# A change to a kernel

A Trainium2 kernel in Tile. Each change is traced through the code before it is run; then its result is given, and at the end why.

## The inputs

From the reference program:

~~~python
D_MODEL = 1024
BATCH = 1
SEQ = 1024
DEPTH = 2
DEC_BATCH = 1
DEC_SEQ = 64
PAST_LEN = 512
CHUNK = 64
Q_BLOCK = 128
N_EVEN = (DEPTH + 1) // 2
N_ODD = DEPTH // 2
EPS = 1e-6
SB_HEADS = 8
SB_DIM = 64
SB_WIDTH = SB_HEADS * SB_DIM
HG_HEADS = 4
HG_DK = 128
HG_DV = 128
HG_KW = HG_HEADS * HG_DK
HG_VW = HG_HEADS * HG_DV
EVEN_SPLITS = (SB_WIDTH, 2 * SB_WIDTH, 3 * SB_WIDTH, 3 * SB_WIDTH + HG_KW,
               3 * SB_WIDTH + 2 * HG_KW, 3 * SB_WIDTH + 2 * HG_KW + HG_VW)
EVEN_IN = 3 * SB_WIDTH + 2 * HG_KW + 2 * HG_VW
EVEN_OUT = SB_WIDTH + HG_VW
LRU_WIDTH = D_MODEL
LRU_BLOCKS = 8
LRU_BLK = LRU_WIDTH // LRU_BLOCKS
CONV_W = 4
C_SCALE = 8.0
D_FF = -(-8 * D_MODEL // (3 * 256)) * 256
N_MOD = 6
kernel_name = "hybrid_stickbreak_hgrn2_rglru_stream_step"
f32 = jnp.float32
~~~

The reference program's inputs, by name, type and shape:

~~~text
x_prompt: float32 [1, 1024, 1024]
x_sample: float32 [1, 64, 1024]
cache_sb_k: float32 [1, 1, 512, 8, 64]
cache_sb_v: float32 [1, 1, 512, 8, 64]
state_hgrn: float32 [1, 1, 4, 128, 128]
state_conv: float32 [1, 1, 3, 1024]
state_lru: float32 [1, 1, 1024]
c_prompt: float32 [1, 1024]
c_sample: float32 [1, 1024]
norm_mix: float32 [2, 1024]
norm_ffn: float32 [2, 1024]
w_ada: float32 [2, 1024, 6144]
b_ada: float32 [2, 6144]
w_in_even: float32 [1, 1024, 3584]
w_out_even: float32 [1, 1024, 1024]
hg_gnorm: float32 [1, 512]
hg_lb_logits: float32 [3, 512]
w_in_odd: float32 [1, 1024, 2048]
conv_w: float32 [1, 4, 1024]
conv_b: float32 [1, 1024]
lru_wa: float32 [1, 8, 128, 128]
lru_ba: float32 [1, 1024]
lru_wx: float32 [1, 8, 128, 128]
lru_bx: float32 [1, 1024]
lru_lambda: float32 [1, 1024]
w_out_odd: float32 [1, 1024, 1024]
ffn_wg: float32 [2, 1024, 2816]
ffn_wu: float32 [2, 1024, 2816]
ffn_wd: float32 [2, 2816, 1024]
final_norm: float32 [1024]
~~~

## The kernel

This version passes the check below. Parts that the changes do not touch are left out, as marked.

~~~python
from contextlib import ExitStack
import numpy as np
import concourse.bass as bass
import concourse.tile as tile
from concourse import mybir
from concourse._compat import with_exitstack
F32 = mybir.dt.float32
F32R = mybir.dt.float32r
U8 = mybir.dt.uint8
AF = mybir.ActivationFunctionType
ALU = mybir.AluOpType
P = 128
NP_ = 1024
NS = 64
NT = NP_ + NS
KD = 8
FF = 22
EPS = 1e-6
CH = [(0, 384), (384, 384), (768, 320)]
RNG = [[(0, 384, 0)], [(384, 384, 0)], [(768, 256, 0), (1024, 64, 1)]]
LEVELS = (1, 2, 4, 8, 16, 32)
SOON = 4000
V_NORM, V_LB, V_GN, V_CW, V_CB, V_BA, V_BX, V_LAM, V_BADA, V_H0, V_CV, V_END = (
    0, 40, 52, 56, 88, 96, 104, 112, 120, 216, 224, 248)
@with_exitstack
def hybrid_encoder(ctx: ExitStack, tc: tile.TileContext, I, O):
    nc = tc.nc
    V, S, G, PE = nc.vector, nc.scalar, nc.gpsimd, nc.tensor
    dma = nc.sync.dma_start
    const = ctx.enter_context(tc.tile_pool(name="const", bufs=1))
    unit = ctx.enter_context(tc.tile_pool(name="unit", bufs=8))
    wp = ctx.enter_context(tc.tile_pool(name="wp", bufs=2))
    psum = ctx.enter_context(tc.tile_pool(name="psum", bufs=2, space=bass.MemoryType.PSUM))
    dram = ctx.enter_context(tc.tile_pool(name="dram", bufs=1, space=bass.MemoryType.DRAM))
    def phase_pool(name):
        return tc.tile_pool(name=name, bufs=1, reuse_waits="tile")
    def soon():
        return tc.high_priority(offset=SOON)
    def bank(tag):
        return psum.tile([P, 512], F32, name="ps_" + tag, tag=tag, bufs={"mm": 2, "z": 2, "t": 2, "o": 2}[tag])
    def u(tag, dt=F32, name=None):
        return unit.tile([P, NT], dt, name=name or "u" + tag, tag="u" + tag)
    def split(src, hi, lo, lo_eng=None):
        S.copy(hi, src)
        (lo_eng or G).tensor_sub(lo, src, hi.bitcast(F32))
    def raw_tile():
        return wp.tile([P, 1024], F32, name="w_raw", tag="w_raw")
    def load_w(src, pool=None, tag="w"):
        pool = pool or wp
        raw = raw_tile()
        dma(raw, src)
        hi = pool.tile([P, 1024], F32R, name="w_hi", tag=tag + "_hi", bufs=2)
        lo = pool.tile([P, 1024], F32R, name="w_lo", tag=tag + "_lo", bufs=2)
        with soon():
            split(raw, hi, lo)
        return hi, lo
    def passes(w, h, k):
        hi, lo = w
        return ((hi, h[0][k]), (hi, h[1][k]), (lo, h[0][k]))
    def gemm_chunk(w, h, consume, ci, ks):
        c0, n = CH[ci]
        ps = bank("mm")
        last = 3 * len(ks) - 1
        i = 0
        for k in ks:
            for a, b in passes(w, h, k):
                PE.matmul(ps[:, :n], a[:, k * P:(k + 1) * P], b[:, c0:c0 + n], start=(i == 0), stop=(i == last))
                i += 1
        with soon():
            consume(ci, c0, n, ps[:, :n])
    def gemm(w, h, consume, ks=range(KD)):
        for ci in range(3):
            gemm_chunk(w, h, consume, ci, ks)
    def gemm_group(blocks, h):
        for ci in range(3):
            for w, consume in blocks:
                gemm_chunk(w, h, consume, ci, range(KD))
    vec = const.tile([P, V_END], F32, name="vec")
    c_sb = const.tile([P, KD, 2], F32, name="c_sb")
    ident = const.tile([P, P], F32, name="ident")
    masks = const.tile([P, 6, P], U8, name="masks")
    causal = const.tile([P, P], F32, name="causal")
    strict = const.tile([P, P], F32, name="strict")
    ones = const.tile([P, P], F32, name="ones")
    eps = const.tile([P, 1], F32, name="eps")
    sc = const.tile([P, KD, 2], F32, name="sc")
    mods = [const.tile([P, 48, 2], F32, name=f"mods{l}") for l in range(2)]
    scale = [[const.tile([P, KD, 2], F32, name=f"scale{l}{i}") for i in range(2)] for l in range(2)]
    dma(c_sb, I["cT"])
    dma(vec, I["vecs"])
    G.memset(ones, 1.0)
    G.memset(eps, EPS)
    S.activation(sc, c_sb, AF.Sigmoid)
    V.tensor_mul(sc, sc, c_sb)
    def load_consts():
        dma(ident, I["ident"])
        dma(causal, I["causal"])
        dma(strict, I["strict"])
        mraw = raw_tile()
        dma(mraw[:, :768], I["masks"])
        V.tensor_copy(masks.rearrange("p a b -> p (a b)"), mraw[:, :768])
    def mod(l, i):
        return mods[l][:, i * KD:(i + 1) * KD, :]
    def finish_mods(l, i, j0=0, j1=KD):
        m = mods[l][:, i * KD + j0:i * KD + j1, :]
        b = vec[:, V_BADA + l * 48 + i * KD + j0:V_BADA + l * 48 + i * KD + j1]
        V.tensor_add(m, m, b.unsqueeze(2).to_broadcast([P, j1 - j0, 2]))
        if i in (2, 5):
            V.tensor_scalar_add(m, m, 1.0)
        if i in (1, 4):
            w = i // 3
            g = vec[:, V_NORM + (2 * l + w) * KD + j0:V_NORM + (2 * l + w) * KD + j1]
            V.scalar_tensor_tensor(scale[l][w][:, j0:j1, :], m, 1.0, g.unsqueeze(2).to_broadcast([P, j1 - j0, 2]),
                                   ALU.add, ALU.mult)
    def mods_pe(t):
        raw = raw_tile()
        dma(raw, I["ada0"][t])
        ps = bank("o")
        for k in range(KD):
            PE.matmul(ps[:, :2], raw[:, k * P:(k + 1) * P], sc[:, k, :], start=(k == 0), stop=(k == KD - 1))
        V.tensor_copy(mods[0][:, t, :], ps[:, :2])
    def load_cbc(pool, tag, v0, k0, nk):
        t = pool.tile([P, 2, nk], F32, name="cbc", tag=tag)
        dma(t, I["cT2"][:, k0:k0 + nk].partition_broadcast(P))
        for v in range(2):
            sg = raw_tile()
            S.activation(sg[:, :nk], t[:, v, :], AF.Sigmoid)
            V.tensor_mul(t[:, v, :], t[:, v, :], sg[:, :nk])
        return t
    def mods_dve(dst, row, cb, junk, k0, nk):
        raw = raw_tile()
        dma(raw[:, :nk], I["adaT"][row][:, k0:k0 + nk])
        for v in range(2):
            V.scalar_tensor_tensor(junk(), raw[:, :nk], 1.0, cb[:, v, :], ALU.mult, ALU.mult,
                                   accum_out=dst[:, v:v + 1])
    def slots(pool, tag, bufs, n, per, width=384):
        box = []
        def get():
            i = len(box) % (n * per)
            if len(box) < n * per and i % per == 0:
                get.tiles.append(pool.tile([P, per, width], F32, name="ntmp", tag=tag, bufs=bufs))
            box.append(0)
            return get.tiles[i // per][:, i % per, :]
        get.tiles = []
        return get
    def norm_stats(ci, x, tmp):
        c0, n = CH[ci]
        accs = [tmp()[:, :n], tmp()[:, :n]]
        for k in range(KD):
            xs = x[k][:, c0:c0 + n]
            e = 1 if k in (1, 4, 7) else 0
            if k < 2:
                S.activation(accs[e], xs, AF.Square)
            else:
                sq = tmp()[:, :n]
                S.activation(sq, xs, AF.Square)
                (G if e else V).tensor_add(accs[e], accs[e], sq)
        ps = bank("o")
        for e in range(2):
            PE.matmul(ps[:, :n], ones, accs[e], start=(e == 0), stop=(e == 1))
        rs = tmp()[:, :n]
        S.activation(rs, ps[:, :n], AF.Sqrt, bias=eps, scale=1.0 / 1024)
        V.reciprocal(rs, rs)
        return rs
    def norm_apply(ci, k, x, rs, l, w, h, tmp):
        c0, n = CH[ci]
        v = tmp()[:, :n]
        V.tensor_mul(v, x[k][:, c0:c0 + n], rs)
        for r0, rn, b in RNG[ci]:
            o = r0 - c0
            V.tensor_scalar(v[:, o:o + rn], v[:, o:o + rn], scale[l][w][:, k, b:b + 1],
                            mods[l][:, (3 * w) * KD + k, b:b + 1], ALU.mult, ALU.add)
        split(v, h[0][k][:, c0:c0 + n], h[1][k][:, c0:c0 + n])
    def new_h(hi_tag, lo_tag):
        return [u(hi_tag, F32R, "h_hi") for _ in range(KD)], [u(lo_tag, F32R, "h_lo") for _ in range(KD)]
    def norm_into(l, w, hi_tag, lo_tag, x, tmp):
        box = []
        def after(ci):
            if not box:
                box.append(new_h(hi_tag, lo_tag))
            rs = norm_stats(ci, x, tmp)
            for k in range(KD):
                norm_apply(ci, k, x, rs, l, w, box[0], tmp)
        return box, after
    def project(ws, hs, x, gate, after=None):
        nk = len(ws)
        for ci, (c0, n) in enumerate(CH):
            for m in range(KD):
                ps = bank("z" if m % 2 else "t")
                i = 0
                for (whi, wlo), (hhi, hlo) in zip(ws, hs):
                    for a, b in ((whi, hhi), (whi, hlo), (wlo, hhi)):
                        PE.matmul(ps[:, :n], a[:, m * P:(m + 1) * P], b[:, c0:c0 + n],
                                  start=(i == 0), stop=(i == 3 * nk - 1))
                        i += 1
                with soon():
                    for r0, rn, b in RNG[ci]:
                        V.scalar_tensor_tensor(x[m][:, r0:r0 + rn], ps[:, r0 - c0:r0 - c0 + rn], gate[:, m, b:b + 1],
                                               x[m][:, r0:r0 + rn], ALU.mult, ALU.add)
            if after is not None:
                after(ci)
    def ffn(l, x, h, fp, after, extra=None):
        pend = []
        def down(fs, aft=None):
            ws = [load_w(I["wd"][l, f], fp, "wd") for f, _ in fs]
            project(ws, [hh for _, hh in fs], x, mod(l, 5), aft)
        def gate_up(f, wx=None):
            sg = {}
            hid = [None, None]
            def gate_c(ci, c0, n, ps):
                sg[ci] = fp.tile([P, 384], F32, name="sg", bufs=6 if f < 2 else 6)
                S.activation(sg[ci][:, :n], ps, AF.Silu)
            def up_c(ci, c0, n, ps):
                if hid[0] is None:
                    hid[:] = [fp.tile([P, NT], F32R, name="hid_hi", bufs=3), fp.tile([P, NT], F32R, name="hid_lo", bufs=3)]
                t = sg[ci][:, :n]
                V.tensor_mul(t, t, ps)
                split(t, hid[0][:, c0:c0 + n], hid[1][:, c0:c0 + n], V)
            pool, tag = (fp, "wd") if wx else (None, "w")
            wg = load_w(I["wg"][l, f], pool, tag)
            wu = load_w(I["wu"][l, f], pool, tag)
            return [(wg, gate_c), (wu, up_c)], (f, hid)
        b0, p0 = gate_up(0)
        b1, p1 = gate_up(1, True)
        gemm_group(b0 + b1, h)
        pend += [p0, p1]
        for f in range(2, FF):
            blocks, p = gate_up(f)
            for w, consume in blocks:
                gemm(w, h, consume)
            pend.append(p)
            if len(pend) == 3:
                down(pend[:2])
                pend = pend[2:]
            if extra:
                extra(f)
        down(pend, after)
    o_dram = dram.tile([KD, P, NT], F32, name="o_dram")
    wi = I["w_in_even"]
    with phase_pool("mix") as mp:
        def sm(shape, name, dt=F32):
            return mp.tile(shape, dt, name=name, tag="sm", bufs=5)
        ntmp = lambda: sm([P, 384], "ntmp")
        btmp = slots(mp, "W", 4, 3, 5)
        x = [u("A", name="x") for _ in range(KD)]
        for c0, n in CH:
            for k in range(KD):
                dma(x[k][:, c0:c0 + n], I["xT"][:, k, c0:c0 + n])
        rs = [norm_stats(ci, x, ntmp) for ci in range(3)]
        h = new_h("B", "C")
        first = [wi[4], wi[8]]
        ws = []
        banks = {}
        for k in range(KD):
# ... lines 255 to 258 left out
            for ci in range(3):
                norm_apply(ci, k, x, rs[ci], 0, 0, h, btmp)
            if k == 0:
                ws = [load_w(s_) for s_ in first]
                for bi in range(2):
                    for ci in range(3):
                        banks[bi, ci] = bank(("mm", "mm", "t", "z", "z", "t")[3 * bi + ci])
            for bi in range(2):
                for ci, (c0, n) in enumerate(CH):
                    for i, (a, b) in enumerate(passes(ws[bi], h, k)):
                        PE.matmul(banks[bi, ci][:, :n], a[:, k * P:(k + 1) * P], b[:, c0:c0 + n],
                                  start=(k == 0 and i == 0), stop=(k == KD - 1 and i == 2))
        load_consts()
        def copy_to(dst):
            def c(ci, c0, n, ps):
                S.copy(dst[:, c0:c0 + n], ps)
            return c
        def attn_in(pr):
            kf, vf, qf = (u("A", name=nm) for nm in ("kf", "vf", "qf"))
            if pr == 0:
                for bi, t in enumerate((kf, vf)):
                    for ci, (c0, n) in enumerate(CH):
                        copy_to(t)(ci, c0, n, banks[bi, ci][:, :n])
            else:
                gemm(load_w(wi[4 + pr]), h, copy_to(kf))
                gemm(load_w(wi[8 + pr]), h, copy_to(vf))
            gemm(load_w(wi[pr]), h, copy_to(qf))
            dma(O["kT"][:, pr, :], kf)
            dma(O["vT"][:, pr, :], vf)
            return kf, vf, qf
        def pcopy(dst, src):
            G.tensor_scalar(dst, src, 1.0, 0.0, ALU.mult, ALU.add)
        def attn(pr, kf, vf, qf):
            for hh in range(2):
                r = 64 * hh
                ck = sm([P, 512], "ck")
                dma(ck[r:r + 64], I["ckT"][r:r + 64, pr, :])
                cv = sm([P, 4, 64], "cv")
                dma(cv, I["cv"][:, :, pr * P + r:pr * P + r + 64])
                ks = mp.tile([P, 1600], F32R, name="ks", tag="kv", bufs=3)
                for d0, src in ((0, kf[:, :1024]), (1024, ck), (1536, kf[:, 1024:])):
                    d1 = d0 + src.shape[1]
                    pcopy(ks[r:r + 64, d0:d1], src[r:r + 64])
                    G.tensor_sub(ks[64 - r:128 - r, d0:d1], src[r:r + 64], ks[r:r + 64, d0:d1].bitcast(F32))
                vs = mp.tile([P, 13, 2, 64], F32R, name="vs", tag="kv", bufs=3)
                S.copy(vs[:, 8:12, 0, :], cv)
                V.tensor_sub(vs[:, 8:12, 1, :], cv, vs[:, 8:12, 0, :].bitcast(F32))
                for tg in range(3):
                    ps = bank("t").rearrange("p (a b) -> p a b", a=4)
                    nt = 4 if tg < 2 else 1
                    rows = P if tg < 2 else 64
                    for a in range(nt):
                        c0 = (tg * 4 + a) * P
                        PE.transpose(ps[:rows, a, :], vf[:, c0:c0 + rows], ident)
                    d0 = tg * 4 if tg < 2 else 12
                    src = ps[:rows, 0:nt, r:r + 64]
                    S.copy(vs[:rows, d0:d0 + nt, 0, :], src)
                    V.tensor_sub(vs[:rows, d0:d0 + nt, 1, :], src, vs[:rows, d0:d0 + nt, 0, :].bitcast(F32))
                for g in range(5):
                    attn_block(pr, r, g, qf, ks, vs)
        def attn_block(pr, r, g, qf, ks, vs):
            q0 = 256 * g
            nq = 256 if g < 4 else 64
            M = P if g < 4 else 64
            qs = sm([P, 2, 256], "qs", F32R)
            for rr in (r, 64 - r):
                pcopy(qs[rr:rr + 64, 0, :nq], qf[r:r + 64, q0:q0 + nq])
            for rr in (r, 64 - r):
                G.tensor_sub(qs[rr:rr + 64, 1, :nq], qf[r:r + 64, q0:q0 + nq], qs[r:r + 64, 0, :nq].bitcast(F32))
            subs = []
            for s in range(2 if g < 4 else 1):
                nk = (2 * g + s + 1) * P if g < 4 else 576
                k0 = 0 if g < 4 else 1024
                W = mp.tile([P, 2, 1024], F32, name="W", tag="W", bufs=4)
                for b0 in range(0, nk, 512):
                    bn = min(512, nk - b0)
                    z = bank("z")
                    for j in range(2):
                        PE.matmul(z[:M, :bn], qs[:, j, s * P:s * P + M], ks[:, k0 + b0:k0 + b0 + bn],
                                  start=(j == 0), stop=(j == 1))
                    S.activation(W[:M, 0, b0:b0 + bn], z[:M, :bn], AF.Sigmoid, scale=-0.125)
# ... lines 340 to 342 left out
                V.tensor_tensor_scan(om[:, d:nk][:, ::-1], om[:, d:nk][:, ::-1], causal[:M, :M][:, ::-1],
                                     1.0, ALU.mult, ALU.max)
                G.tensor_mul(be[:, d:nk], be[:, d:nk], strict[:M, :M])
                if d:
                    V.tensor_tensor_scan(om[:, 0:d][:, ::-1], om[:, 0:d][:, ::-1], om[:, 0:d][:, ::-1],
                                         om[:, d:d + 1], ALU.mult, ALU.bypass)
                V.tensor_mul(be[:, 0:nk - 1], be[:, 0:nk - 1], om[:, 1:nk])
                subs.append(be)
            po = bank("o")
            if g < 4:
                tiles = [(kt, 256 if kt <= 2 * g else 128) for kt in range(2 * g + 2)]
                for t0 in range(0, len(tiles), 2):
                    pt = bank("t")
                    off = 0
                    for kt, _ in tiles[t0:t0 + 2]:
                        for s in range(2):
                            if kt <= 2 * g + s:
                                PE.transpose(pt[:, off:off + P], subs[s][:, kt * P:(kt + 1) * P], ident)
                                off += P
                    wt = mp.tile([P, 2, 512], F32R, name="wt", tag="wt", bufs=2)
                    S.copy(wt[:, 0, :off], pt[:, :off])
                    V.tensor_sub(wt[:, 1, :off], pt[:, :off], wt[:, 0, :off].bitcast(F32))
                    off = 0
                    for kt, w_ in tiles[t0:t0 + 2]:
                        for j in range(2):
                            PE.matmul(po[:, 256 - w_:256], vs[:, kt].rearrange("p a b -> p (a b)"),
                                      wt[:, j, off:off + w_], start=(kt == 0 and j == 0),
                                      stop=(kt == 2 * g + 1 and j == 1), skip_group_check=True)
                        off += w_
            else:
                pt = bank("t")
                for kt in range(5):
                    kn = P if kt < 4 else 64
                    PE.transpose(pt[:kn, kt * 64:kt * 64 + 64], subs[0][:, kt * P:kt * P + kn], ident[:64, :64])
                wt = mp.tile([P, 2, 512], F32R, name="wt", tag="wt", bufs=2)
# ... lines 378 to 380 left out
                for kt in range(5):
                    kn = P if kt < 4 else 64
                    for j in range(2):
                        PE.matmul(po[:, :64], vs[:kn, 8 + kt].rearrange("p a b -> p (a b)"),
                                  wt[:kn, j, kt * 64:kt * 64 + 64], start=(kt == 0 and j == 0),
                                  stop=(kt == 4 and j == 1))
            ot = sm([64, 2, 256], "ot")
            with soon():
                S.copy(ot[:, 0, :nq], po[64:128, :nq])
                V.tensor_add(ot[:, 1, :nq], po[0:64, :nq], ot[:, 0, :nq])
            dma(o_dram[pr, r:r + 64, q0:q0 + nq], ot[:, 1, :nq])
        lb = const.tile([P, 4], F32, name="lb")
        olb = const.tile([P, 4], F32, name="olb")
        def hgrn_consts():
            lg = vec[:, V_LB:V_LB + 12].rearrange("p (r h) -> p r h", r=3)
            mx = sm([P, 4], "mx")
            e3 = sm([P, 3, 4], "e3")
            V.tensor_max(mx, lg[:, 0, :], lg[:, 1, :])
            V.tensor_max(mx, mx, lg[:, 2, :])
            V.tensor_sub(e3, lg, mx.unsqueeze(1).to_broadcast([P, 3, 4]))
            S.activation(e3, e3, AF.Exp)
            V.tensor_add(mx, e3[:, 0, :], e3[:, 1, :])
            V.tensor_add(mx, mx, e3[:, 2, :])
            V.reciprocal(mx, mx)
            V.tensor_mul(lb, e3[:, 0, :], mx)
            V.tensor_scalar(olb, lb, -1.0, 1.0, ALU.mult, ALU.add)
        def hgrn_in(hd):
            def un(name):
                if hd % 2 or name == "hvT":
                    return u("A", name=name)
                return mp.tile([P, NT], F32, name=name, tag="W", bufs=4)
            Q, K, F, gt, vf = (un(nm) for nm in ("hQ", "hK", "hF", "hg", "hvT"))
            def q_c(ci, c0, n, ps):
                t = ntmp()[:, :n]
                S.activation(t, ps, AF.Sigmoid)
                V.scalar_tensor_tensor(Q[:, c0:c0 + n], ps, 128.0 ** -0.5, t, ALU.mult, ALU.mult)
            def f_c(ci, c0, n, ps):
                S.activation(F[:, c0:c0 + n], ps, AF.Sigmoid)
                V.tensor_scalar(F[:, c0:c0 + n], F[:, c0:c0 + n], olb[:, hd:hd + 1], lb[:, hd:hd + 1],
                                ALU.mult, ALU.add)
                V.tensor_scalar(K[:, c0:c0 + n], F[:, c0:c0 + n], -1.0, 1.0, ALU.mult, ALU.add)
            def g_c(ci, c0, n, ps):
                S.activation(gt[:, c0:c0 + n], ps, AF.Sigmoid)
                V.tensor_mul(gt[:, c0:c0 + n], gt[:, c0:c0 + n], ps)
            gemm(load_w(wi[16 + hd]), h, f_c)
            gemm(load_w(wi[12 + hd]), h, q_c)
            gemm(load_w(wi[20 + hd]), h, copy_to(vf))
            gemm(load_w(wi[24 + hd]), h, g_c)
            return Q, K, F, gt, vf
        def hgrn(hd, Q, K, F, gt, vf):
            vt = mp.tile([P, 9, P], F32, name="vt", tag="kv", bufs=3)
            A = mp.tile([P, 9, P], F32, name="A", tag="kv", bufs=3)
            def tok_major(dst, src):
                for tg in range(3):
                    ps = bank("t").rearrange("p (a b) -> p a b", a=4)
                    nt = 4 if tg < 2 else 1
                    rows = P if tg < 2 else 64
                    for a in range(nt):
                        c0 = (tg * 4 + a) * P
                        PE.transpose(ps[:rows, a, :], src[:, c0:c0 + rows], ident)
                    S.copy(dst[:rows, tg * 4:tg * 4 + nt, :], ps[:rows, :nt, :])
            tok_major(vt, vf)
            def level(mask):
                for tg in range(3):
                    ps = bank("z").rearrange("p (a b) -> p a b", a=4)
                    nt = 4 if tg < 2 else 1
                    L = P if tg < 2 else 64
                    for a in range(nt):
                        c0 = (tg * 4 + a) * P
                        PE.matmul(ps[:L, a, :L], K[:, c0:c0 + L], Q[:, c0:c0 + L], start=True, stop=True)
                    dst = A[:L, tg * 4:tg * 4 + nt, :L]
                    src = ps[:L, :nt, :L]
                    if mask is None:
                        V.tensor_mul(dst, src, ident[:L, :L].unsqueeze(1).to_broadcast([L, nt, L]))
                    else:
                        V.copy_predicated(dst, masks[:L, mask, :L].unsqueeze(1).to_broadcast([L, nt, L]), src)
            level(None)
            V.tensor_mul(Q, Q, F)
            for li, m in enumerate(LEVELS):
                level(li)
                nb = NT // (2 * m)
                tv = F.rearrange("p (b two m) -> p b two m", two=2, m=m)[:, :, :, 0]
                qv = Q.rearrange("p (b two m) -> p b two m", two=2, m=m)
                kv = K.rearrange("p (b two m) -> p b two m", two=2, m=m)
                G.tensor_mul(kv[:, :, 0, :], kv[:, :, 0, :], tv[:, :, 1].unsqueeze(2).to_broadcast([P, nb, m]))
                V.tensor_mul(qv[:, :, 1, :], qv[:, :, 1, :], tv[:, :, 0].unsqueeze(2).to_broadcast([P, nb, m]))
                V.tensor_mul(tv[:, :, 0], tv[:, :, 0], tv[:, :, 1])
            for tg in range(2):
                ps = bank("z").rearrange("p (a b) -> p a b", a=4)
                for a in range(4):
                    c0 = (tg * 4 + a) * P
                    PE.matmul(ps[:64, a, :64], K[:, c0:c0 + 64], Q[:, c0 + 64:c0 + 128], start=True, stop=True)
                S.copy(A[:64, tg * 4:tg * 4 + 4, 64:128], ps[:64, :, :64])
            tv = F[:, :NP_].rearrange("p (b two m) -> p b two m", two=2, m=64)[:, :, :, 0]
            qv = Q[:, :NP_].rearrange("p (b two m) -> p b two m", two=2, m=64)
            kv = K[:, :NP_].rearrange("p (b two m) -> p b two m", two=2, m=64)
            G.tensor_mul(kv[:, :, 0, :], kv[:, :, 0, :], tv[:, :, 1].unsqueeze(2).to_broadcast([P, 8, 64]))
            V.tensor_mul(qv[:, :, 1, :], qv[:, :, 1, :], tv[:, :, 0].unsqueeze(2).to_broadcast([P, 8, 64]))
            V.tensor_mul(tv[:, :, 0], tv[:, :, 0], tv[:, :, 1])
            kt = mp.tile([P, 9, P], F32, name="kt", tag="wt", bufs=2)
            tok_major(kt, K)
            St = mp.tile([P, 10, P], F32, name="St", tag="wt", bufs=2)
            hs0 = St[:, 9, :]
            dma(hs0, I["s0"][:, hd, :])
            for n in range(8):
                ps = bank("t")
                PE.matmul(ps[:, :P], kt[:, n, :], vt[:, n, :], start=True, stop=True)
                if n == 0:
                    V.tensor_copy(St[:, 0, :], ps[:, :P])
# ... lines 490 to 497 left out
            for tg in range(3):
                po = bank("z")
                nt = 4 if tg < 2 else 1
                L = P if tg < 2 else 64
                for a in range(nt):
                    n = tg * 4 + a
                    c0 = n * P
                    po_n = po[:, a * P:a * P + L]
                    PE.matmul(po_n, vt[:L, n, :], A[:L, n, :L], start=True, stop=(n == 0))
                    if n > 0:
                        PE.matmul(po_n, St[:, n - 1, :] if n < 8 else hs0, Q[:, c0:c0 + L],
                                  start=False, stop=True)
                w_ = nt * L
                c0 = tg * 512
                sq = sm([P, 512], "hsq")[:, :w_]
                S.activation(sq, po[:, :w_], AF.Square)
                pn = bank("o")
                PE.matmul(pn[:, :w_], ones, sq, start=True, stop=True)
                S.activation(sq, pn[:, :w_], AF.Sqrt, bias=eps, scale=1.0 / 128)
                V.reciprocal(sq, sq)
                V.tensor_mul(sq, sq, po[:, :w_])
                V.scalar_tensor_tensor(sq, sq, vec[:, V_GN + hd:V_GN + hd + 1], gt[:, c0:c0 + w_], ALU.mult, ALU.mult)
                dma(o_dram[4 + hd, :, c0:c0 + w_], sq)
        half = const.tile([P, 24, 2, 2], F32, name="half")
        def ada_half(k, rows):
            cb = load_cbc(mp, "cb", 0, 512 * k, 512) if rows[0] == 0 else ada_half.cb
            ada_half.cb = cb
            for r_ in rows:
                mods_dve(half[:, r_, k], r_, cb, lambda: sm([P, 512], "junk", mybir.dt.bfloat16), 512 * k, 512)
        a_in = attn_in(0)
        for pr in range(4):
            attn(pr, *a_in)
            if pr < 3:
                a_in = attn_in(pr + 1)
            else:
                hgrn_consts()
                h_in = hgrn_in(0)
        for hd in range(4):
            hgrn(hd, *h_in)
            if hd < 3:
                h_in = hgrn_in(hd + 1)
            ada_half(hd // 2, range(12 * (hd % 2), 12 * (hd % 2) + 12))
        V.tensor_add(mods[0][:, 16:40, :], half[:, :, 0, :], half[:, :, 1, :])
        for i in (2, 3, 4):
            finish_mods(0, i)
        x = [u("B", name="x") for _ in range(KD)]
        for k in range(KD):
            dma(x[k], I["xT"][:, k, :])
        box, after = norm_into(0, 1, "A", "C", x, slots(mp, "W", 4, 3, 5))
        for g in range(4):
            hs, ws = [], []
            for j in range(2):
                kt = 2 * g + j
                if g < 2:
                    hi, lo = u("C", F32R, "o_hi"), u("C", F32R, "o_lo")
                else:
                    tag, nb = (("W", 4), ("W", 4), ("kv", 3), ("wt", 2))[kt - 4]
                    hi, lo = (mp.tile([P, NT], F32R, name=nm, tag=tag, bufs=nb) for nm in ("o_hi", "o_lo"))
                for c0, n in ((0, 512), (512, 512), (1024, 64)):
                    raw = sm([P, 512], "o_raw")[:, :n]
                    dma(raw, o_dram[kt, :, c0:c0 + n])
                    split(raw, hi[:, c0:c0 + n], lo[:, c0:c0 + n], V)
                hs.append((hi, lo))
                ws.append(load_w(I["w_out_even"][kt]))
            project(ws, hs, x, mod(0, 2), after if g == 3 else None)
    with phase_pool("ffn0") as fp:
        ntmp = lambda: fp.tile([P, 384], F32, name="ntmp", bufs=10)
        cb = load_cbc(fp, "cb", 0, 0, 1024)
        todo = [(0, 5, j) for j in range(KD)] + [(1, i, j) for i in range(6) for j in range(KD)]
        def ada_some(n):
            for _ in range(min(n, len(todo))):
                l, i, j = todo.pop(0)
                t = i * KD + j
                mods_dve(mods[l][:, t, :], l * 48 + t - 16, cb,
                         lambda: fp.tile([P, 1024], mybir.dt.bfloat16, name="junk", bufs=1), 0, 1024)
                if j == KD - 1:
                    finish_mods(l, i)
        ada_some(8)
        box2, after = norm_into(1, 0, "A", "C", x, ntmp)
        ffn(0, x, box[0], fp, after, lambda f: ada_some(3))
    h = box2[0]
    with phase_pool("odd") as gp:
        un = lambda name, dt=F32, w=NT: gp.tile([P, w], dt, name=name, tag="un", bufs=8)
        lam = vec[:, V_LAM:V_LAM + 8]
        ls, ls2, t1, t2, t3 = (gp.tile([P, 8], F32, name=nm) for nm in ("ls", "ls2", "t1", "t2", "t3"))
# ... lines 583 to 594 left out
        V.tensor_scalar_min(t1, lam, 0.0)
        V.scalar_tensor_tensor(t1, t3, -2.0, t1, ALU.mult, ALU.add)
        V.tensor_scalar_mul(ls, t1, 8.0)
        V.tensor_scalar_mul(ls2, t1, -8.0)
        convp = gp.tile([P, KD, 3], F32, name="convp")
        convs = gp.tile([P, KD, 3], F32, name="convs")
        lrup = gp.tile([P, KD], F32, name="lrup")
        lrus = gp.tile([P, KD], F32, name="lrus")
        wio = I["w_in_odd"]
        OS = 1027
        def odd_in(j, wx=False):
            t = {}
            def g_c(ci, c0, n, ps):
                if "ge" not in t:
                    t["ge"] = un("ge")
                S.activation(t["ge"][:, c0:c0 + n], ps, AF.Gelu_apprx_tanh)
            def x_c(ci, c0, n, ps):
                if "xp" not in t:
                    t["xp"] = un("xp", F32, 1096)
                m = min(n, NP_ - c0)
                S.copy(t["xp"][:, 3 + c0:3 + c0 + m], ps[:, :m])
                if m < n:
                    S.copy(t["xp"][:, OS + 3:OS + 67], ps[:, m:n])
            pool, tag = (gp, "wx") if wx else (None, "w")
            return [(load_w(wio[8 + j], pool, tag), x_c), (load_w(wio[j], pool, tag), g_c)], t
        def odd_mid(j, t):
# ... lines 621 to 635 left out
            gw = gp.tile([P, 2, P], F32, name="gw", bufs=1)
            dma(gw[:, 0, :], I["lru_wa"][:, j, :])
            dma(gw[:, 1, :], I["lru_wx"][:, j, :])
            gwh = gp.tile([P, 2, P], F32R, name="gwh", bufs=2)
            gwl = gp.tile([P, 2, P], F32R, name="gwl", bufs=2)
# ... lines 641 to 645 left out
                def r_c(ci, c0, n, ps):
                    S.activation(tg[:, c0:c0 + n], ps, AF.Sigmoid, bias=bias)
# ... lines 648 to 665 left out
            hi = gp.tile([P, NT], F32R, name="o_hi", bufs=2)
            lo = gp.tile([P, NT], F32R, name="o_lo", bufs=2)
            split(ge, hi, lo)
            return hi, lo
        box, after = norm_into(1, 1, "A", "C", x, slots(gp, "un", 8, 6, 2))
# ... lines 671 to 690 left out
    with phase_pool("ffn1") as fp:
        ntmp = lambda: fp.tile([P, 384], F32, name="ntmp", bufs=10)
        def final(ci):
            c0, n = CH[ci]
            rs = norm_stats(ci, x, ntmp)
            for k in range(KD):
                y = ntmp()[:, :n]
                V.scalar_tensor_tensor(y, x[k][:, c0:c0 + n], vec[:, V_NORM + 32 + k:V_NORM + 33 + k], rs,
                                       ALU.mult, ALU.mult)
                dma(O["yT"][:, k, c0:c0 + n], y)
# ... lines 701 to 728 left out
    vs = [np.concatenate([feat(g["norm_mix"][0]), feat(g["norm_ffn"][0]), feat(g["norm_mix"][1]),
                          feat(g["norm_ffn"][1]), feat(g["final_norm"])], axis=1),
          feat(g["hg_lb_logits"]).reshape(P, 12), feat(g["hg_gnorm"][0]),
          t(feat(g["conv_w"][0]).transpose(0, 2, 1)).reshape(P, 32), feat(g["conv_b"][0]),
          feat(g["lru_ba"][0]), feat(g["lru_bx"][0]), feat(g["lru_lambda"][0]),
          feat(g["b_ada"]).reshape(P, 96), feat(g["state_lru"][0, 0]),
# ... lines 735 to 743 left out
_OUT = {"yT": (P, KD, NT), "kT": (P, 4, NT), "vT": (P, 4, NT), "Sp": (P, 4, P), "Ss": (P, 4, P),
        "convp": (P, KD, 3), "convs": (P, KD, 3), "lrup": (P, KD), "lrus": (P, KD)}
def kernel(**inputs):
# ... lines 747 to 750 left out
    ins = {k: nc.dram_tensor(f"in_{k}", a.shape, mybir.dt.from_np(a.dtype), kind="ExternalInput").ap()
           for k, a in d.items()}
    outs = {k: nc.dram_tensor(f"out_{k}", s, F32, kind="ExternalOutput").ap() for k, s in _OUT.items()}
# ... lines 754 to 768 left out
~~~

## The check

Each version is built for the chip and then run in the instruction-level simulator with its race detector on. The run must end, and the outputs must be finite and agree with the reference within bounds. A version can fail by a data race, a semaphore race, a deadlock, NaN or inf, wrong values, a read of memory that it has not written, or a refusal by the build. The simulator fills memory that was never written with NaN and refuses most reads of bytes that still belong to an earlier tile. Tile gives a tile its slot at its first write; tiles of one tag take their slots in the order in which the code first writes them, while other ready work may be reordered; a deadlock over slots is found when the kernel is built. The race detector takes semaphore waits and drains, with what follows from them, as order. Queue order serves between TensorE's matmuls and transposes, except in the row-tile case below; on another engine it does not order a compute instruction's write after an earlier compute instruction's read, whatever the distance. It also counts as data races, when nothing orders them, two engines on one PSUM bank and 32-partition quadrant, reads included; two matmuls from different row tiles of one tiling mode into one bank and quadrant; and two Pool instructions in which different Q7 cores both read or both write the same 16 partitions, the cores being counted from each operand's start partition. A wait on an engine's compute instruction covers its earlier compute instructions. Most reads of SBUF or PSUM bytes last written under another tensor's name are refused, padding included.

## Change 1, to the kernel above

~~~diff
--- before.py
+++ after.py
@@ -20,6 +20,7 @@
 RNG = [[(0, 384, 0)], [(384, 384, 0)], [(768, 256, 0), (1024, 64, 1)]]
 LEVELS = (1, 2, 4, 8, 16, 32)
 SOON = 4000
+LATE = 4000
 V_NORM, V_LB, V_GN, V_CW, V_CB, V_BA, V_BX, V_LAM, V_BADA, V_H0, V_CV, V_END = (
     0, 40, 52, 56, 88, 96, 104, 112, 120, 216, 224, 248)
 @with_exitstack
@@ -36,6 +37,8 @@
         return tc.tile_pool(name=name, bufs=1, reuse_waits="tile")
     def soon():
         return tc.high_priority(offset=SOON)
+    def later():
+        return tc.high_priority(offset=-LATE)
     def bank(tag):
         return psum.tile([P, 512], F32, name="ps_" + tag, tag=tag, bufs={"mm": 2, "z": 2, "t": 2, "o": 2}[tag])
     def u(tag, dt=F32, name=None):
@@ -57,6 +60,7 @@
     def passes(w, h, k):
         hi, lo = w
         return ((hi, h[0][k]), (hi, h[1][k]), (lo, h[0][k]))
+    tick = []
     def gemm_chunk(w, h, consume, ci, ks):
         c0, n = CH[ci]
         ps = bank("mm")
@@ -68,6 +72,8 @@
                 i += 1
         with soon():
             consume(ci, c0, n, ps[:, :n])
+        if tick:
+            tick[0]()
     def gemm(w, h, consume, ks=range(KD)):
         for ci in range(3):
             gemm_chunk(w, h, consume, ci, ks)
@@ -199,7 +205,7 @@
                                                x[m][:, r0:r0 + rn], ALU.mult, ALU.add)
             if after is not None:
                 after(ci)
-    def ffn(l, x, h, fp, after, extra=None):
+    def ffn(l, x, h, fp, after):
         pend = []
         def down(fs, aft=None):
             ws = [load_w(I["wd"][l, f], fp, "wd") for f, _ in fs]
@@ -232,14 +238,12 @@
             if len(pend) == 3:
                 down(pend[:2])
                 pend = pend[2:]
-            if extra:
-                extra(f)
         down(pend, after)
     o_dram = dram.tile([KD, P, NT], F32, name="o_dram")
     wi = I["w_in_even"]
     with phase_pool("mix") as mp:
         def sm(shape, name, dt=F32):
-            return mp.tile(shape, dt, name=name, tag="sm", bufs=5)
+            return mp.tile(shape, dt, name=name, tag="sm", bufs=3)
         ntmp = lambda: sm([P, 384], "ntmp")
         btmp = slots(mp, "W", 4, 3, 5)
         x = [u("A", name="x") for _ in range(KD)]
@@ -286,43 +290,39 @@
             dma(O["kT"][:, pr, :], kf)
             dma(O["vT"][:, pr, :], vf)
             return kf, vf, qf
-        def pcopy(dst, src):
-            G.tensor_scalar(dst, src, 1.0, 0.0, ALU.mult, ALU.add)
-        def attn(pr, kf, vf, qf):
-            for hh in range(2):
-                r = 64 * hh
-                ck = sm([P, 512], "ck")
-                dma(ck[r:r + 64], I["ckT"][r:r + 64, pr, :])
-                cv = sm([P, 4, 64], "cv")
-                dma(cv, I["cv"][:, :, pr * P + r:pr * P + r + 64])
-                ks = mp.tile([P, 1600], F32R, name="ks", tag="kv", bufs=3)
-                for d0, src in ((0, kf[:, :1024]), (1024, ck), (1536, kf[:, 1024:])):
-                    d1 = d0 + src.shape[1]
-                    pcopy(ks[r:r + 64, d0:d1], src[r:r + 64])
-                    G.tensor_sub(ks[64 - r:128 - r, d0:d1], src[r:r + 64], ks[r:r + 64, d0:d1].bitcast(F32))
-                vs = mp.tile([P, 13, 2, 64], F32R, name="vs", tag="kv", bufs=3)
-                S.copy(vs[:, 8:12, 0, :], cv)
-                V.tensor_sub(vs[:, 8:12, 1, :], cv, vs[:, 8:12, 0, :].bitcast(F32))
-                for tg in range(3):
-                    ps = bank("t").rearrange("p (a b) -> p a b", a=4)
-                    nt = 4 if tg < 2 else 1
-                    rows = P if tg < 2 else 64
-                    for a in range(nt):
-                        c0 = (tg * 4 + a) * P
-                        PE.transpose(ps[:rows, a, :], vf[:, c0:c0 + rows], ident)
-                    d0 = tg * 4 if tg < 2 else 12
-                    src = ps[:rows, 0:nt, r:r + 64]
-                    S.copy(vs[:rows, d0:d0 + nt, 0, :], src)
-                    V.tensor_sub(vs[:rows, d0:d0 + nt, 1, :], src, vs[:rows, d0:d0 + nt, 0, :].bitcast(F32))
-                for g in range(5):
-                    attn_block(pr, r, g, qf, ks, vs)
-        def attn_block(pr, r, g, qf, ks, vs):
+        def attn_prep(pr, hh, kf, vf, qf):
+            r = 64 * hh
+            ck = sm([P, 512], "ck")
+            dma(ck[r:r + 64], I["ckT"][r:r + 64, pr, :])
+            cv = sm([P, 4, 64], "cv")
+            dma(cv, I["cv"][:, :, pr * P + r:pr * P + r + 64])
+            ks = mp.tile([P, 1600], F32R, name="ks", tag="kv", bufs=3)
+            for d0, src in ((0, kf[:, :1024]), (1024, ck), (1536, kf[:, 1024:])):
+                d1 = d0 + src.shape[1]
+                S.copy(ks[r:r + 64, d0:d1], src[r:r + 64])
+                G.tensor_sub(ks[64 - r:128 - r, d0:d1], src[r:r + 64], ks[r:r + 64, d0:d1].bitcast(F32))
+            vs = mp.tile([P, 13, 2, 64], F32R, name="vs", tag="kv", bufs=3)
+            S.copy(vs[:, 8:12, 0, :], cv)
+            G.tensor_sub(vs[:, 8:12, 1, :], cv, vs[:, 8:12, 0, :].bitcast(F32))
+            for tg in range(3):
+                ps = bank("t").rearrange("p (a b) -> p a b", a=4)
+                nt = 4 if tg < 2 else 1
+                rows = P if tg < 2 else 64
+                for a in range(nt):
+                    c0 = (tg * 4 + a) * P
+                    PE.transpose(ps[:rows, a, :], vf[:, c0:c0 + rows], ident)
+                d0 = tg * 4 if tg < 2 else 12
+                src = ps[:rows, 0:nt, r:r + 64]
+                S.copy(vs[:rows, d0:d0 + nt, 0, :], src)
+                V.tensor_sub(vs[:rows, d0:d0 + nt, 1, :], src, vs[:rows, d0:d0 + nt, 0, :].bitcast(F32))
+            return ks, vs
+        def attn_w(r, g, qf, ks):
             q0 = 256 * g
             nq = 256 if g < 4 else 64
             M = P if g < 4 else 64
-            qs = sm([P, 2, 256], "qs", F32R)
+            qs = mp.tile([P, 2, 256], F32R, name="qs", tag="qs", bufs=3)
             for rr in (r, 64 - r):
-                pcopy(qs[rr:rr + 64, 0, :nq], qf[r:r + 64, q0:q0 + nq])
+                S.copy(qs[rr:rr + 64, 0, :nq], qf[r:r + 64, q0:q0 + nq])
             for rr in (r, 64 - r):
                 G.tensor_sub(qs[rr:rr + 64, 1, :nq], qf[r:r + 64, q0:q0 + nq], qs[r:r + 64, 0, :nq].bitcast(F32))
             subs = []
@@ -348,6 +348,10 @@
                                          om[:, d:d + 1], ALU.mult, ALU.bypass)
                 V.tensor_mul(be[:, 0:nk - 1], be[:, 0:nk - 1], om[:, 1:nk])
                 subs.append(be)
+            return subs
+        def attn_o(pr, r, g, subs, vs):
+            q0 = 256 * g
+            nq = 256 if g < 4 else 64
             po = bank("o")
             if g < 4:
                 tiles = [(kt, 256 if kt <= 2 * g else 128) for kt in range(2 * g + 2)]
@@ -406,7 +410,7 @@
             V.tensor_scalar(olb, lb, -1.0, 1.0, ALU.mult, ALU.add)
         def hgrn_in(hd):
             def un(name):
-                if hd % 2 or name == "hvT":
+                if hd % 2 == 0 or name == "hvT":
                     return u("A", name=name)
                 return mp.tile([P, NT], F32, name=name, tag="W", bufs=4)
             Q, K, F, gt, vf = (un(nm) for nm in ("hQ", "hK", "hF", "hg", "hvT"))
@@ -441,23 +445,27 @@
                     S.copy(dst[:rows, tg * 4:tg * 4 + nt, :], ps[:rows, :nt, :])
             tok_major(vt, vf)
             def level(mask):
+                out = []
                 for tg in range(3):
-                    ps = bank("z").rearrange("p (a b) -> p a b", a=4)
+                    ps = bank("z" if tg % 2 == 0 else "t").rearrange("p (a b) -> p a b", a=4)
                     nt = 4 if tg < 2 else 1
                     L = P if tg < 2 else 64
                     for a in range(nt):
                         c0 = (tg * 4 + a) * P
                         PE.matmul(ps[:L, a, :L], K[:, c0:c0 + L], Q[:, c0:c0 + L], start=True, stop=True)
-                    dst = A[:L, tg * 4:tg * 4 + nt, :L]
-                    src = ps[:L, :nt, :L]
+                    out.append((A[:L, tg * 4:tg * 4 + nt, :L], ps[:L, :nt, :L], L, nt))
+                return mask, out
+            def merge(mask, out):
+                for dst, src, L, nt in out:
                     if mask is None:
                         V.tensor_mul(dst, src, ident[:L, :L].unsqueeze(1).to_broadcast([L, nt, L]))
                     else:
                         V.copy_predicated(dst, masks[:L, mask, :L].unsqueeze(1).to_broadcast([L, nt, L]), src)
-            level(None)
+            lv = level(None)
             V.tensor_mul(Q, Q, F)
+            merge(*lv)
             for li, m in enumerate(LEVELS):
-                level(li)
+                lv = level(li)
                 nb = NT // (2 * m)
                 tv = F.rearrange("p (b two m) -> p b two m", two=2, m=m)[:, :, :, 0]
                 qv = Q.rearrange("p (b two m) -> p b two m", two=2, m=m)
@@ -465,6 +473,7 @@
                 G.tensor_mul(kv[:, :, 0, :], kv[:, :, 0, :], tv[:, :, 1].unsqueeze(2).to_broadcast([P, nb, m]))
                 V.tensor_mul(qv[:, :, 1, :], qv[:, :, 1, :], tv[:, :, 0].unsqueeze(2).to_broadcast([P, nb, m]))
                 V.tensor_mul(tv[:, :, 0], tv[:, :, 0], tv[:, :, 1])
+                merge(*lv)
             for tg in range(2):
                 ps = bank("z").rearrange("p (a b) -> p a b", a=4)
                 for a in range(4):
@@ -518,41 +527,58 @@
                 V.tensor_mul(sq, sq, po[:, :w_])
                 V.scalar_tensor_tensor(sq, sq, vec[:, V_GN + hd:V_GN + hd + 1], gt[:, c0:c0 + w_], ALU.mult, ALU.mult)
                 dma(o_dram[4 + hd, :, c0:c0 + w_], sq)
-        half = const.tile([P, 24, 2, 2], F32, name="half")
-        def ada_half(k, rows):
-            cb = load_cbc(mp, "cb", 0, 512 * k, 512) if rows[0] == 0 else ada_half.cb
-            ada_half.cb = cb
-            for r_ in rows:
-                mods_dve(half[:, r_, k], r_, cb, lambda: sm([P, 512], "junk", mybir.dt.bfloat16), 512 * k, 512)
-        a_in = attn_in(0)
-        for pr in range(4):
-            attn(pr, *a_in)
-            if pr < 3:
-                a_in = attn_in(pr + 1)
-            else:
-                hgrn_consts()
-                h_in = hgrn_in(0)
+        part = const.tile([P, 24, 2], F32, name="part")
+        def ada_part(k):
+            cb = load_cbc(mp, "cb", 0, 256 * k, 256)
+            dst = part if k else mods[0][:, 16:40, :]
+            for r_ in range(24):
+                mods_dve(dst[:, r_, :], r_, cb, lambda: sm([P, 256], "junk", mybir.dt.bfloat16), 256 * k, 256)
+            if k:
+                V.tensor_add(mods[0][:, 16:40, :], mods[0][:, 16:40, :], part)
+        ins = {0: attn_in(0)}
+        pend = None
+        prep = attn_prep(0, 0, *ins[0])
+        for hd in range(8):
+            pr, hh = divmod(hd, 2)
+            ks, vs = prep
+            for g in range(5):
+                subs = attn_w(64 * hh, g, ins[pr][2], ks)
+                if pend:
+                    attn_o(*pend)
+                pend = (pr, 64 * hh, g, subs, vs)
+                if g == 0 and hh == 0:
+                    with later():
+                        if pr < 3:
+                            ins[pr + 1] = attn_in(pr + 1)
+                        else:
+                            hgrn_consts()
+                            h_in = hgrn_in(0)
+                if g == 2 and hd < 7:
+                    prep = attn_prep((hd + 1) // 2, 1 - hh, *ins[(hd + 1) // 2])
+        attn_o(*pend)
         for hd in range(4):
+            nxt = None
+            if hd < 3:
+                with later():
+                    nxt = hgrn_in(hd + 1)
+            with later():
+                ada_part(hd)
             hgrn(hd, *h_in)
-            if hd < 3:
-                h_in = hgrn_in(hd + 1)
-            ada_half(hd // 2, range(12 * (hd % 2), 12 * (hd % 2) + 12))
-        V.tensor_add(mods[0][:, 16:40, :], half[:, :, 0, :], half[:, :, 1, :])
+            h_in = nxt
         for i in (2, 3, 4):
             finish_mods(0, i)
         x = [u("B", name="x") for _ in range(KD)]
         for k in range(KD):
             dma(x[k], I["xT"][:, k, :])
-        box, after = norm_into(0, 1, "A", "C", x, slots(mp, "W", 4, 3, 5))
+        box, after = norm_into(0, 1, "A", "C", x, slots(mp, "kv", 3, 3, 4))
         for g in range(4):
             hs, ws = [], []
             for j in range(2):
                 kt = 2 * g + j
-                if g < 2:
-                    hi, lo = u("C", F32R, "o_hi"), u("C", F32R, "o_lo")
+                if g < 3:
+                    hi, lo = (u("C" if g < 2 else "A", F32R, nm) for nm in ("o_hi", "o_lo"))
                 else:
-                    tag, nb = (("W", 4), ("W", 4), ("kv", 3), ("wt", 2))[kt - 4]
-                    hi, lo = (mp.tile([P, NT], F32R, name=nm, tag=tag, bufs=nb) for nm in ("o_hi", "o_lo"))
+                    hi, lo = (mp.tile([P, NT], F32R, name=nm, tag="W", bufs=4) for nm in ("o_hi", "o_lo"))
                 for c0, n in ((0, 512), (512, 512), (1024, 64)):
                     raw = sm([P, 512], "o_raw")[:, :n]
                     dma(raw, o_dram[kt, :, c0:c0 + n])
@@ -574,7 +600,15 @@
                     finish_mods(l, i)
         ada_some(8)
         box2, after = norm_into(1, 0, "A", "C", x, ntmp)
-        ffn(0, x, box[0], fp, after, lambda f: ada_some(3))
+        cnt = [0]
+        def ada_tick():
+            cnt[0] += 1
+            if cnt[0] > 12 and cnt[0] % 2 == 0:
+                with later():
+                    ada_some(1)
+        tick.append(ada_tick)
+        ffn(0, x, box[0], fp, after)
+        tick.clear()
     h = box2[0]
     with phase_pool("odd") as gp:
         un = lambda name, dt=F32, w=NT: gp.tile([P, w], dt, name=name, tag="un", bufs=8)
~~~

### Trace

1. Diff, hunk by hunk:
 - `LATE`, `later()`: a negative priority offset.
 - `tick`: a hook at the end of `gemm_chunk`, empty outside ffn0.
 - `ffn` loses `extra`.
 - `sm`: tag "sm" goes from `bufs=5` to `bufs=3`.
 - `attn` becomes `attn_prep`, `attn_w` and `attn_o`. `pcopy` becomes `S.copy`, one `V.tensor_sub` moves to G, and `qs` gets its own tag with 3 slots.
 - `hgrn_in`: even heads take uA, odd heads take W.
 - `level` splits from `merge`; PSUM tags z, t, z.
 - `ada_half` becomes `ada_part` (`part`, four quarters of 256).
 - The head loop is pipelined; norm temporaries move to "kv"; the o_hi/o_lo tags change.
 - ffn0 uses `ada_tick`.

2. `attn_prep` operands. `S.copy(ks[r:r + 64, d0:d1], src[r:r + 64])` is SBUF to SBUF with equal widths. `S.copy(qs[rr:rr + 64, 0, :nq], qf[r:r + 64, ...])` starts at partition 0 or 64. `G.tensor_sub(vs[:, 8:12, 1, :], cv, vs[:, 8:12, 0, :]...)` has SBUF operands only. The PSUM-sourced subtraction stays on V, as the Trainium skill's PSUM page demands, since GpSimd cannot reach PSUM. No illegal operand here.

3. Could "kv" (3 slots) lock? Head 0 holds ks0 and vs0. At g=2, ks1 takes the third slot and vs1 needs a release of ks0, whose last readers are the z matmuls of `attn_w` g=4. Meanwhile the new prep's transposes hold both "t" banks, so `attn_o` of g=2 cannot get `pt`, and its two W tiles stay held.
 - W at that point: g=2 holds 2 and g=3 takes the two released by `attn_o` of g=1, which precedes the prep. g=4 finds none.
 - The g=4 matmuls write only z: `range(0, 576, 512)` gives two tiles in two z banks, and `qs` has 3 slots. They need no W slot, so they finish, ks0 is released, vs1 gets its slot and the t banks drain. Tight, but open on the printed lines (340 to 342 are left out).

4. uA slots (8). `attn_in(pr + 1)` makes 3 + 3. At pr=3, `hgrn_in(0)` adds 5 to the 3 of pair 3, making 8, with pair 2 already read to the end. `hgrn_in(1)` takes W 4 of 4 after the last `attn_o`, plus one uA tile. `hgrn_in(2)` takes 5 beside that one. The count fits.

5. Tag "sm" with three slots at its first user: `ntmp = lambda: sm([P, 384], "ntmp")` and `rs = [norm_stats(ci, x, ntmp) for ci in range(3)]`. In `norm_stats`: `accs = [tmp()[:, :n], tmp()[:, :n]]`, then `sq = tmp()[:, :n]` for k=2 to 7, then `rs = tmp()[:, :n]`.
 - ci=0: accs[0] and accs[1] take two slots at k=0 and 1. Each sq takes the third and is released after its add. After the `ones` matmul the accumulators go, and rs0 takes a slot. Live afterwards: rs0.
 - ci=1: rs0, accs[0], accs[1] make 3 of 3. The sq of k=2 is a fourth tile.
 - With five slots the worst point was ci=2: rs0, rs1, two accs, one sq, exactly 5. The former count is therefore the minimum of that order.

6. Question: can a slot be freed before that sq is written? The accumulators are read by `PE.matmul(ps[:, :n], ones, accs[e], ...)`, which needs the adds of k=2 to 7, hence the sq itself. That leaves rs0, whose readers are `norm_apply(ci, k, x, rs[ci], 0, 0, h, btmp)` with ci=0 for all eight k. These stand later in the code, but ready work may be reordered, so the question is whether they can become ready.

7. `norm_apply` reads `scale[0][0][:, k, b:b + 1]` and `mods[0][:, k, b:b + 1]`. The writer of those columns is `mods_pe(t)`, followed by `finish_mods`. No printed line calls `mods_pe`; `ada_part` writes only columns 16 to 39 of `mods[0]`. Everything between the definition of `mods_pe` and the `for k in range(KD):` loop is printed, so the call that feeds the loop's `norm_apply` can only be in lines 255 to 258, left out, inside that loop and after the three `norm_stats`.
 - `mods_pe` has `ps = bank("o")`, and `norm_stats` also has `ps = bank("o")`. Tiles of one tag are first written in code order, so the "o" tiles go stats 0, stats 1, stats 2, then `mods_pe`.
 - The stats 1 tile is first written by the matmul on ci=1's accumulators, which awaits the sq of k=2.

8. The cycle: sq(ci=1, k=2) waits for a release of rs0; rs0 waits for `norm_apply(0, k)`; that waits for `scale` and `mods` from `mods_pe`; `mods_pe` waits for its "o" tile, which comes after the "o" tile of ci=1; that one waits for sq(ci=1, k=2). Priorities cannot break it, since each link is a data dependence or the order within a tag.
 - Independent of the missing lines, a second link points the same way. `btmp = slots(mp, "W", 4, 3, 5)` gives call 3k+ci the cell (3k+ci) mod 15, so the second W tile (cells 5 to 9) is first written in code at call 5, which is k=1, ci=2. That needs rs2, and rs0 needs k up to 7.

9. Remaining places, briefly.
 - `level` and `merge`: three PSUM tiles are live, z, t, z, against two slots each, released by `merge`. Matmuls read K and Q before their rescaling, and `merge` reads only PSUM, so deferring it changes no value.
 - `ada_part`: k=0 writes `mods[0][:, 16:40, :]`, and k=1 to 3 write `part` and add it, so four quarters of 256 sum to 1024. Nothing reads `part` unwritten.
 - `ada_tick`: each ffn has 22 blocks × 2 GEMMs × 3 chunks = 132 calls. The even counts 14 to 132 give 60 ticks, and 8 were done first, making 68 against 8 + 48 = 56 entries. The work completes.
 - kv as norm temporaries: `slots(mp, "kv", 3, 3, 4)` gives 12 cells from 3 slots, all kv tiles of hgrn being finished by code order. The tile `rs` is call 9 of the 17 in each chunk (2 accs, 6 sq, then rs), and the next 8 cells do not reach it before 12 calls. It survives.

10. Weighing. Data values and engine legality hold in the changed parts, and the tight kv wait of step 3 opens. The "sm" reduction leaves the opening norm with four live tiles over three slots, and the only tile that could be released depends on work queued behind it in tag "o". That cycle holds on every schedule and is met at the start of the mix phase, while the kernel is being built. The forecast is a deadlock over slots.

Verdict before the run: it deadlocks (chance of passing: 4 in 100).

### Result

The version deadlocked.

~~~text
DeadlockException: Deadlock detected!
Tile ntmp_158 (needed by I-159, InstActivation from kernel.py::162) is waiting for a slot of tag 'sm' of pool 'mix' (bufs=3); all of that tag's slots are held by ntmp_151, ntmp_154, ntmp_155.
Tile w_raw_267 (needed by I-268, InstDMACopy from kernel.py::54) is waiting for a slot of tag 'w_raw' (without tag= or offset=, a tile's tag is its name) of pool 'wp' (bufs=2); all of that tag's slots are held by w_raw_226, w_raw_238.
Tile cbc_5731 (needed by I-5732, InstDMACopy from kernel.py::130) is waiting for a slot of tag 'cb' of pool 'mix' (bufs=1); all of that tag's slots are held by cbc_4973.
If the tiles on a line above must be live at the same time, raise bufs= for their tag or give some of them another tag.
  line 788, in kernel: with tile.TileContext(nc) as tc:
~~~

## Trying a fix

Steps 5 to 8 found this: ntmp_158 is the fourth "sm" tile over three slots. Restoring five would add 4096 bytes to a nearly full SBUF. Statistics get a ring of 20 cells over the idle W slots (19 suffice); `btmp` moves to idle kv, since retained rs cells pin W.

~~~diff
--- before.py
+++ after.py
@@ -246,10 +246,11 @@
             return mp.tile(shape, dt, name=name, tag="sm", bufs=3)
         ntmp = lambda: sm([P, 384], "ntmp")
-        btmp = slots(mp, "W", 4, 3, 5)
+        stmp = slots(mp, "W", 4, 4, 5)
+        btmp = slots(mp, "kv", 3, 3, 4)
         x = [u("A", name="x") for _ in range(KD)]
         for c0, n in CH:
             for k in range(KD):
                 dma(x[k][:, c0:c0 + n], I["xT"][:, k, c0:c0 + n])
-        rs = [norm_stats(ci, x, ntmp) for ci in range(3)]
+        rs = [norm_stats(ci, x, stmp) for ci in range(3)]
         h = new_h("B", "C")
         first = [wi[4], wi[8]]
~~~

The 27 calls put the three rs tiles in cells 8, 17 and 6, and no later call overwrites one before its use. The four W and three kv tiles are free at the start, and both tags keep their sizes, so no space is added. Attention takes the slots after `norm_apply`. The main risk is a second deadlock in the pipelined heads, where kv, W and "t" are tight, or a race there. Chance of passing: 72 in 100.

The patched version passed the check.

The run confirms that the build orders the whole kernel and that the pipelined heads pass; the patched version was not run on a chip. The patch cures the fault and keeps every hunk of the change. It gives up three of the 15 `btmp` cells, and the first `ks` and `vs` tiles now also wait for `norm_apply`. That five "sm" slots would not fit was counted, not built.

## Why change 1 failed

The rule: a slot frees only after its tile's last access, and tiles of one tag are first written in code order. With `bufs=5` the peak of two `rs`, two `accs` and one `sq` just fitted, so no statistic had to wait for `norm_apply`.

On a chip. The build stops while the instructions are being ordered, so no program exists and nothing reaches a chip.

The trace in hindsight. The forecast of a deadlock was right, and steps 5 to 8 decided it. Recounted: 5 tiles at the old peak, 4 at the new block, 60 ticks, 68 against 56 entries.

Step 7 inferred the `mods_pe` call inside left-out lines. The message supports it: the two raw tiles that hold "w_raw" are 12 ids apart, which fits one call (two tiles, one DMA, eight matmuls, one copy). Step 8's second link, through the W cells, was not needed, and the message does not test it. Step 9 says that `merge` reads only PSUM; it also reads `ident` or `masks`, which the level loop never writes, so its conclusion stands.

The patched version keeps the tight "kv" wait of step 3 and the schedules of steps 4 and 9, and it passed. So those waits do open in the build, and the simulator found no race or wrong value there.

To carry over. When a change lowers `bufs` of a shared scratch tag, count the live tiles at that tag's busiest user, including results kept across loop trips, and check whether the readers that would free those results wait on the blocked tile themselves, by data or by the order of first writes within some tag.
